# A change to a kernel

A Trainium2 kernel in Tile. Each change is traced through the code before it is run; then its result is given, and at the end why.

## The inputs

From the reference program:

~~~python
D_MODEL = 1024
BATCH = 1
SEQ = 256
DEPTH = 2
HEAD_DIM = 64
RET_HEADS = 4
FOX_HEADS = 4
RWKV_HEADS = 4
RET_W = RET_HEADS * HEAD_DIM
FOX_W = FOX_HEADS * HEAD_DIM
RWKV_W = RWKV_HEADS * HEAD_DIM
RET_CHUNK = 128
FOX_BLOCK = 128
ROPE_BASE = 10000.0
DECAY_LORA = 64
AAA_LORA = 64
GATE_LORA = 128
N_BRANCH = 3
D_FF = -(-(8 * D_MODEL) // (3 * 256)) * 256
NORM_EPS = 1e-6
RET_GN_EPS = 1e-5
RWKV_GN_EPS = 64e-5
RET_COLS = 4 * RET_W
FOX_COLS = 3 * FOX_W + FOX_HEADS
RWKV_COLS = 3 * RWKV_W + DECAY_LORA + AAA_LORA + GATE_LORA
GATE_COLS = N_BRANCH * D_MODEL
IN_COLS = RET_COLS + FOX_COLS + RWKV_COLS + GATE_COLS
kernel_name = "hybrid_retention_fox_rwkv7_gated_block"
_drawn_inputs = setup_inputs
def setup_inputs(seed: int = 0) -> dict:
    key = jax.random.key(seed)
    ks = jax.random.split(key, 32)
    f32 = jnp.float32
    nrm = lambda k, shape, s: (jax.random.normal(k, shape, f32) * s)
    L, D = DEPTH, D_MODEL
    return {
        "x": nrm(ks[0], (BATCH, SEQ, D), 1.0),
        "mix_norm": 1.0 + nrm(ks[1], (L, D), 0.02),
        "w_in": nrm(ks[2], (L, D, IN_COLS), D ** -0.5),
        "ret_gn": 1.0 + nrm(ks[3], (L, RET_W), 0.02),
        "fox_q_norm": 1.0 + nrm(ks[4], (L, HEAD_DIM), 0.02),
        "fox_k_norm": 1.0 + nrm(ks[5], (L, HEAD_DIM), 0.02),
        "fox_f_bias": 2.0 + nrm(ks[6], (L, FOX_HEADS), 0.5),
        "rwkv_mu": jax.random.uniform(ks[7], (L, RWKV_COLS), f32),
        "rwkv_w0": nrm(ks[8], (L, RWKV_W), 0.5),
        "rwkv_w2": nrm(ks[9], (L, DECAY_LORA, RWKV_W), 0.1),
        "rwkv_a0": nrm(ks[10], (L, RWKV_W), 0.1),
        "rwkv_a2": nrm(ks[11], (L, AAA_LORA, RWKV_W), 0.1),
        "rwkv_g2": nrm(ks[12], (L, GATE_LORA, RWKV_W), GATE_LORA ** -0.5),
        "rwkv_k_k": 0.85 + nrm(ks[13], (L, RWKV_W), 0.02),
        "rwkv_k_a": 1.0 + nrm(ks[14], (L, RWKV_W), 0.02),
        "rwkv_r_k": nrm(ks[15], (L, RWKV_W), 0.1),
        "rwkv_gn": 1.0 + nrm(ks[16], (L, RWKV_W), 0.02),
        "p_ret": nrm(ks[17], (L, RET_W, D), RET_W ** -0.5),
        "p_fox": nrm(ks[18], (L, FOX_W, D), FOX_W ** -0.5),
        "p_rwkv": nrm(ks[19], (L, RWKV_W, D), RWKV_W ** -0.5),
        "w_out": nrm(ks[20], (L, D, D), D ** -0.5),
        "ffn_norm": 1.0 + nrm(ks[21], (L, D), 0.02),
        "w_gate_up": nrm(ks[22], (L, D, 2 * D_FF), D ** -0.5),
        "w_down": nrm(ks[23], (L, D_FF, D), D_FF ** -0.5),
    }
def setup_inputs(seed=0):
    import zlib
    import numpy as np
    out = dict(_drawn_inputs(seed))
    spreads = {}
    factors = {'ret_gn': 6.434,
     'fox_q_norm': 8.0,
     'fox_k_norm': 8.0,
     'rwkv_k_k': 64.0,
     'rwkv_k_a': 5.611,
     'rwkv_gn': 6.255,
     'ffn_norm': 4.565}
    for name, (base, spread) in spreads.items():
        noise = np.random.default_rng([zlib.crc32(name.encode()), seed]).standard_normal(out[name].shape)
        drawn = base * np.exp(spread * noise) if base else spread * noise
        out[name] = __import__('jax').numpy.asarray(drawn.astype(out[name].dtype))
    for name, factor in factors.items():
        out[name] = (out[name] * factor).astype(out[name].dtype)
    return out
~~~

## The kernel

This version passes the check below. Parts that the changes do not touch are left out, as marked.

~~~python
from contextlib import ExitStack
import numpy as np
import concourse.bass as bass
import concourse.tile as tile
from concourse import mybir
F32 = mybir.dt.float32
F32R = mybir.dt.float32r
AF = mybir.ActivationFunctionType
ALU = mybir.AluOpType
AX = mybir.AxisListType
P = 128
T = 256
DM = 1024
KT = DM // P
DEPTH = 2
HD = 64
DFF = 2816
FT = DFF // P
C = 32
NC = T // C
NEG = 1e30
HALF_EXP = -0.5 * float(np.exp(-0.5))
def _consts():
# ... lines 24 to 36 left out
    lg = np.log1p(-np.exp2(-5.0 - np.arange(4, dtype=np.float64)))
# ... lines 38 to 45 left out
    tt = np.arange(C)
    d["gmask"] = np.concatenate([s[:, None] <= tt[None, :], s[:, None] < tt[None, :]], 1).astype(f)
    krow = (p // C) % 2 == 1
    d["keye"] = ((s[:, None] == tt[None, :]) & krow[:, None]).astype(f)
    d["vrow"] = (krow[:, None] / 64.0).astype(f)
    cols = [1e-6, 1e-6 * 0.5, 1e-5 * 0.5, 64e-5 * 0.5, 1.0, 10 * np.log(2.0), 0.0]
# ... lines 52 to 63 stand in the diff
P_OFF = {}
_o = 0
for _k, _n in PARAMS:
# ... lines 67 to 72 stand in the diff
    f = {k: np.asarray(v) for k, v in inp.items()}
    out = {}
# ... lines 75 to 81 stand in the diff
        cols = {
            "mixg": fm(f["mix_norm"][l], 8), "ffng": fm(f["ffn_norm"][l], 8), "mu": fm(f["rwkv_mu"][l], 8),
# ... lines 84 to 89 left out
        pr.append(np.concatenate([cols[k] for k, _ in PARAMS], 1))
# ... lines 91 to 98 left out
    win, wv = [], []
# ... lines 100 to 108 left out
    pp, wo, wg, wd = [], [], [], []
# ... lines 110 to 121 left out
class Kernel:
    def __init__(self, ctx, tc, d, depth=DEPTH, debug=None):
# ... lines 124 to 127 left out
        self.cp = e(tc.tile_pool(name="cp", bufs=1))
        self.raw = e(tc.tile_pool(name="raw", bufs=2))
        self.spl = e(tc.tile_pool(name="spl", bufs=4))
        self.xp = e(tc.tile_pool(name="xp", bufs=4))
        self.ps = e(tc.tile_pool(name="ps", bufs=4, space=bass.MemoryType.PSUM))
# ... lines 133 to 135 left out
        for j in range(4):
            t = self.xp.tile([P, 2, T], F32, tag="x", bufs=5, name=f"x0_{j}")
            nc.sync.dma_start(t, d["xt"][:, 2 * j:2 * j + 2, :])
# ... lines 139 to 157 stand in the diff
    def nm(self, s):
        self.uid += 1
        return f"{s}_{self.uid}"
    def blocks(self, src, n, width=P, per=8):
        nc = self.nc
        raw = self.raw.tile([P, 2080], F32, tag="raw", name=self.nm("raw"))
        nc.sync.dma_start(raw[:, :n * width], src)
        got = []
        for s in range(0, n, per):
            m = min(per, n - s)
            r = raw[:, s * width:(s + m) * width]
            hi = self.spl.tile([P, 1040], F32R, tag="whi", name=self.nm("whi"))
            lo = self.spl.tile([P, 1040], F32R, tag="wlo", name=self.nm("wlo"))
            nc.scalar.copy(hi[:, :m * width], r)
            nc.vector.tensor_tensor(out=lo[:, :m * width], in0=r, in1=hi[:, :m * width].bitcast(F32), op=ALU.subtract)
            for i in range(m):
                got.append((hi[:, i * width:(i + 1) * width], lo[:, i * width:(i + 1) * width]))
        return got
    def mm3(self, out, w, x, first, last):
        nc = self.nc
        (wh, wl), (xh, xl) = w, x
        nc.tensor.matmul(out, wh, xh, start=first, stop=False)
        nc.tensor.matmul(out, wh, xl, start=False, stop=False)
        nc.tensor.matmul(out, wl, xh, start=False, stop=last)
    def gemm_pair(self, src, xs):
        ps = self.ps.tile([P, 2, T], F32, tag="mm", name=self.nm("mm"))
# ... lines 184 to 192 left out
    def rsqrt(self, pool, tag, ss, scale, eps_half, shape, bufs=None):
        nc = self.nc
        z = pool.tile(shape, F32, tag=tag, bufs=bufs, name=self.nm("z"))
        y = pool.tile(shape, F32, tag=tag, bufs=bufs, name=self.nm("y"))
        u = pool.tile(shape, F32, tag=tag, bufs=bufs, name=self.nm("u"))
        nc.vector.tensor_scalar(out=z, in0=ss, scalar1=0.5 * scale, scalar2=eps_half, op0=ALU.mult, op1=ALU.add)
        nc.scalar.activation(y, z, AF.Ln, scale=2.0)
        nc.scalar.activation(y, y, AF.Exp, scale=-0.5)
        nc.scalar.activation(u, y, AF.Square)
        nc.vector.scalar_tensor_tensor(out=u, in0=u, scalar=-1.0, in1=z, op0=ALU.mult, op1=ALU.mult)
        nc.vector.scalar_tensor_tensor(out=y, in0=u, scalar=1.5, in1=y, op0=ALU.add, op1=ALU.mult)
        return y
    def split(self, pool, src, shape, tags, scale=None):
        nc = self.nc
        hi = pool.tile(shape, F32R, tag=tags[0], name=self.nm("hi"))
        lo = pool.tile(shape, F32R, tag=tags[1], name=self.nm("lo"))
        hf = hi.bitcast(F32)
        if scale is None:
            nc.scalar.copy(hi, src)
            nc.vector.tensor_tensor(out=lo, in0=src, in1=hf, op=ALU.subtract)
        else:
            nc.scalar.activation(hi, src, AF.Copy, scale=scale)
            nc.vector.scalar_tensor_tensor(out=lo, in0=src, scalar=scale, in1=hf, op0=ALU.mult, op1=ALU.subtract)
        return hi, lo
    def norm(self, l, gname, natural):
        nc = self.nc
        xs = []
        acc = self.xp.tile([P, 2, T], F32, tag="acc", bufs=1, name=self.nm("acc"))
        for j in range(4):
# ... lines 222 to 224 left out
            for i in range(2):
                g = self.prm(l, gname, 2 * j + i)
                nc.scalar.activation(hi[:, i, :], x[:, i, :], AF.Identity, scale=g)
                nc.vector.scalar_tensor_tensor(out=lo[:, i, :], in0=x[:, i, :], scalar=g,
                                               in1=hi[:, i, :].bitcast(F32), op0=ALU.mult, op1=ALU.subtract)
                xs.append((hi[:, i, :], lo[:, i, :]))
# ... lines 231 to 244 stand in the diff
            for t in range(2):
                nc.tensor.matmul(pn[:, t:t + 1], tot[:, t * P:(t + 1) * P], self.c["tri"][:, 0, P:P + 1], start=True, stop=True)
            rn = self.rsqrt(self.xp, "rn", pn, 1.0 / DM, 0.5e-6, [P, 2])
        return xs, rstd, rn
    def win(self, l, j, xs):
        return self.gemm_pair(self.d["win"][l, j], xs)
    def gemm_v(self, src, width, xs):
        ps = [self.ps.tile([P, width], F32, tag="mm", name=self.nm("mv")) for _ in range(2)]
# ... lines 253 to 263 left out
    def b2(self, ap):
        return ap.unsqueeze(1).broadcast_to([P, 2, T])
    def layer(self, l):
        tc, nc, d = self.tc, self.nc, self.d
        xs, rstd, rn = self.norm(l, "mixg", True)
# ... lines 269 to 302 stand in the diff
                mx += [(hi[:, i, :], lo[:, i, :]) for i in range(2)]
            for j in range(4):
                ps = self.gemm_pair(d["wo"][l, j], mx)
                x = self.xp.tile([P, 2, T], F32, tag="x", bufs=5, name=self.nm("x"))
# ... lines 307 to 312 stand in the diff
        hs = []
        with ExitStack() as st:
            e = st.enter_context
            hp = e(tc.tile_pool(name="hp", bufs=1))
            ft = e(tc.tile_pool(name="ft", bufs=3))
            for j in range(FT // 2):
                pg = self.gemm_pair(d["wg"][l, j, 0], xs)
                pu = self.gemm_pair(d["wg"][l, j, 1], xs)
# ... lines 321 to 327 left out
            for j in range(4):
# ... lines 329 to 331 left out
                x = self.xp.tile([P, 2, T], F32, tag="x", bufs=5, name=self.nm("x"))
                nc.gpsimd.tensor_tensor(out=x, in0=self.xt[j], in1=t, op=ALU.add)
                self.xt[j] = x
    def t512(self, name, dt=F32):
# ... lines 336 to 342 stand in the diff
        wg = self.t512("wg")
        dst = [r, k, v, wg]
        for j in range(4):
            ps = self.win(l, j, xs)
            pj = self.big.tile([P, 2, T + 1], F32, tag="pj", bufs=2, name=self.nm("pj"))
            nc.gpsimd.memset(pj[:, :, 0:1], 0.0)
            nc.vector.tensor_tensor(out=pj[:, :, 1:], in0=ps, in1=self.b2(rstd), op=ALU.mult)
            dd = self.t512("dd")
            nc.gpsimd.tensor_tensor(out=dd, in0=pj[:, :, 0:T], in1=pj[:, :, 1:], op=ALU.subtract)
            for i in range(2):
                m = 2 * j + i
                nc.vector.scalar_tensor_tensor(out=dst[j][:, i, :], in0=dd[:, i, :], scalar=self.prm(l, "mu", m),
                                               in1=pj[:, i, 1:], op0=ALU.mult, op1=ALU.add)
        return r, k, v, wg, rav
    @staticmethod
    def ch(ap):
        return ap.rearrange("p a (c t) -> p (a c) t", t=C)
    def rwkv(self, l, rw):
        nc, c = self.nc, self.c
        r, k, v, wg, rav = rw
# ... lines 363 to 374 stand in the diff
            nc.tensor.matmul(pa[:, i, :], w2a2[64:128, i * P:(i + 1) * P], wg[64:128, 0, :], start=True, stop=True)
        hb = sm.tile([P, 12], F32, name="hb")
        nc.gpsimd.tensor_scalar(out=hb[:, 0:4], in0=self.prm(l, "w0", 0, 4), scalar1=0.5, scalar2=None, op0=ALU.mult)
        nc.gpsimd.tensor_scalar(out=hb[:, 4:6], in0=self.prm(l, "ka", 0, 2), scalar1=0.5, scalar2=None, op0=ALU.mult)
        nc.gpsimd.tensor_scalar(out=hb[:, 6:8], in0=self.prm(l, "ka", 0, 2), scalar1=-0.5, scalar2=1.0, op0=ALU.mult, op1=ALU.add)
        tw, ta = self.t512("tw"), self.t512("ta")
        for i in range(2):
            nc.scalar.activation(tw[:, i, :], pw[:, i, :], AF.Tanh, scale=0.5, bias=hb[:, i:i + 1])
            nc.scalar.activation(ta[:, i, :], pa[:, i, :], AF.Tanh, scale=0.5, bias=hb[:, 2 + i:3 + i])
        pg = pt("pg")
        for i in range(2):
# ... lines 386 to 400 stand in the diff
        nc.scalar.activation(sq, kkr, AF.Square)
        pss = pt("pss")
        nc.tensor.matmul(fl(pss), c["bones"], fl(sq), start=True, stop=True)
        m, y, u = self.t512("m"), self.t512("y"), self.t512("u")
        nc.vector.tensor_scalar(out=m, in0=pss, scalar1=1e-24, scalar2=None, op0=ALU.max)
        nc.scalar.activation(y, m, AF.Ln, scale=float(2.0 ** 20))
        nc.scalar.activation(y, y, AF.Exp, scale=-0.5, bias=self.cc(5))
        nc.scalar.activation(u, y, AF.Square)
# ... lines 409 to 415 stand in the diff
        nc.vector.scalar_tensor_tensor(out=bk[:, :, 0:C], in0=ch(ka), scalar=0.5, in1=ch(pinv), op0=ALU.mult, op1=ALU.mult)
        k2 = self.t512("k2")
        for i in range(2):
            nc.scalar.activation(k2[:, i, :], ta[:, i, :], AF.Identity, scale=hb[:, 4 + i:5 + i], bias=hb[:, 6 + i:7 + i])
        nc.vector.tensor_tensor(out=k2, in0=k2, in1=k, op=ALU.mult)
        nc.vector.tensor_tensor(out=bk[:, :, C:2 * C], in0=ch(k2), in1=ch(pinv), op=ALU.mult)
        nc.vector.tensor_tensor(out=rav[:, :, 0:C], in0=ch(r), in1=pp[:, :, 1:], op=ALU.mult)
        nc.gpsimd.tensor_copy(rav[:, :, 2 * C:], ch(v))
        rs = self.t2.tile([P, 2, NC, C], F32, tag="t2", name=self.nm("rs"))
        r4 = rav.rearrange("p (a c) x -> p a c x", a=2)
# ... lines 426 to 431 stand in the diff
        pb = pt("pb")
# ... lines 433 to 478 stand in the diff
                        s = slice(h * 64, h * 64 + 64)
                        src = rav[s, a * NC + q, 32:96] if which == 0 else bk[s, a * NC + q, :]
                        nc.tensor.matmul(ptr[s, q, :], src, idn[s, s], start=True, stop=True)
                if which == 0:
# ... lines 483 to 553 stand in the diff
        pv = pt("pv")
        nc.tensor.matmul(fl(pv), c["bones"], fl(ysq), start=True, stop=True)
        rsd = self.rsqrt(self.t2, "t2", pv, 1.0 / HD, 0.5 * 64e-5, [P, 2, T])
        yn = self.t512("yn")
        for a in range(2):
            nc.vector.scalar_tensor_tensor(out=yn[:, a, :], in0=py[:, a].rearrange("p c t -> p (c t)"),
                                           scalar=self.prm(l, "rgn", a), in1=rsd[:, a, :], op0=ALU.mult, op1=ALU.mult)
# ... lines 561 to 573 stand in the diff
        for t in range(2):
# ... lines 575 to 581 stand in the diff
        big, sm = self.big, self.sm
        fl = lambda t: t.rearrange("p a t -> p (a t)")
        pt = lambda n, shape: self.ps.tile(shape, F32, tag="fr", bufs=1, name=self.nm(n))
        na, lf = sm.tile([P, 2, 4], F32, name="na"), sm.tile([P, 2, 4], F32, name="lf")
# ... lines 586 to 590 left out
        for t in range(2):
            nc.tensor.matmul(pc[0:4, :], lf[:, t, :], c["tri"][:, t, :], start=t == 0, stop=t == 1)
        crow = sm.tile([4, T], F32, name="crow")
# ... lines 594 to 600 stand in the diff
        nc.tensor.matmul(pq[:, 1, :], c["tri"][:, 0, P:T], lf[:, 0, :], start=True, stop=False)
# ... lines 602 to 607 stand in the diff
        nc.tensor.matmul(fl(pk), c["bones"], fl(sq), start=True, stop=True)
        rk = self.rsqrt(self.t2, "t2", pk, 1.0 / HD, 0.5e-6, [P, 2, T])
        gqk = sm.tile([P, 1], F32, name="gqk")
        nc.vector.tensor_tensor(out=gqk, in0=self.prm(l, "fq"), in1=self.prm(l, "fk"), op=ALU.mult)
# ... lines 612 to 615 left out
        for t in range(2):
            for a in range(2):
# ... lines 618 to 628 stand in the diff
                nc.tensor.matmul(pl[:, 0:n], q[s, a, t * P:(t + 1) * P], k[s, a, 0:n], start=True, stop=True)
                bias = self.sm.tile([P, T], F32, tag="fbias", bufs=2, name=self.nm("fbias"))
                nc.vector.scalar_tensor_tensor(out=bias[:, 0:n], in0=ck[:, h, 0:n], scalar=cq[:, t, h:h + 1],
                                               in1=c["foxmask"][:, T - n:T], op0=ALU.subtract, op1=ALU.add)
# ... lines 633 to 643 left out
            for b in range(t + 1):
                px = self.ps.tile([P, 4, P], F32, tag="fr", bufs=1, name=self.nm("px"))
                for h in range(4):
                    nc.tensor.transpose(px[:, h, :], lg[:, h, b * P:(b + 1) * P], c["ident"])
                if b == 0:
# ... lines 649 to 654 stand in the diff
            vs = slice(h * 64, h * 64 + 64)
            nc.tensor.matmul(py[s, a, 0:P], v[:, 0, vs], pT0[:, h, 0:P], start=True, stop=True)
# ... lines 657 to 690 stand in the diff
            nc.vector.scalar_tensor_tensor(out=v[:, t], in0=vm[:, t].unsqueeze(2).broadcast_to([P, 4, 64]),
                                           scalar=-1.0 / HD, in1=v[:, t], op0=ALU.mult, op1=ALU.add)
        sg = self.t512("rsg")
        nc.scalar.activation(sg, g, AF.Tanh, scale=0.5)
# ... lines 695 to 715 stand in the diff
        pv = self.ps.tile([P, 2, T], F32, tag="fr", bufs=1, name=self.nm("pvr"))
        nc.tensor.matmul(fl(pv), c["bones"], fl(sq), start=True, stop=True)
        rs = self.rsqrt(self.t2, "t2", pv, 1.0 / HD, 0.5e-5, [P, 2, T])
        for a in range(2):
# ... lines 720 to 726 stand in the diff
            o = self.t512("dbg")
# ... lines 728 to 753 left out
~~~

## The check

Each version is built for the chip and then run in the instruction-level simulator with its race detector on. The run must end, and the outputs must be finite and agree with the reference within bounds. A version can fail by a data race, a semaphore race, a deadlock, NaN or inf, wrong values, a read of memory that it has not written, or a refusal by the build. The simulator fills memory that was never written with NaN and refuses most reads of bytes that still belong to an earlier tile. Tile gives a tile its slot at its first write; tiles of one tag take their slots in the order in which the code first writes them, while other ready work may be reordered; a deadlock over slots is found when the kernel is built.

## Change 1, to the kernel above

~~~diff
--- before.py
+++ after.py
@@ -52,12 +52,16 @@
     d["cc"] = np.broadcast_to(np.array(cols, f)[None, :], (P, len(cols)))
     return {k: np.ascontiguousarray(v.reshape(P, -1), dtype=f) for k, v in d.items()}
 CONSTS = _consts()
-C_SHAPE = {"tri": (2, T), "retmask": (4, T), "tinit": (8, C)}
+C_SHAPE = {"tri": (2, T), "retmask": (4, T), "tinit": (8, C), "smask": (2, T)}
+FETCHED = ("retmask", "cos", "sin", "tinit", "smask")
+C_ORDER = [k for k in CONSTS if k not in FETCHED] + list(FETCHED)
 C_OFF = {}
 _o = 0
-for _k, _v in CONSTS.items():
-    C_OFF[_k] = (_o, _v.shape[1])
-    _o += _v.shape[1]
+for _k in C_ORDER:
+    C_OFF[_k] = (_o, CONSTS[_k].shape[1])
+    _o += CONSTS[_k].shape[1]
+    if _k == C_ORDER[-len(FETCHED) - 1]:
+        C_RES = _o
 C_TOT = _o
 PARAMS = [("mixg", 8), ("ffng", 8), ("mu", 8), ("w0", 2), ("a0", 2), ("kk", 2), ("ka", 2), ("rk", 2),
           ("rgn", 2), ("retgn", 2), ("fq", 1), ("fk", 1), ("fb", 4), ("w2a2", 256), ("g2", 256)]
@@ -67,6 +71,7 @@
     P_OFF[_k] = (_o, _n)
     _o += _n
 P_TOT = _o
+P_RES = P_OFF["w2a2"][0]
 N_IN = 21
 W_PAIRS = {"win": 8, "wout": 8}
 def pack_inputs(inp, depth=DEPTH):
@@ -75,7 +80,7 @@
     def fm(a, n):
         return a.reshape(n, P).T
     out["xt"] = np.ascontiguousarray(f["x"][0].T.reshape(KT, P, T).transpose(1, 0, 2))
-    out["const"] = np.concatenate([CONSTS[k] for k in CONSTS], 1)
+    out["const"] = np.concatenate([CONSTS[k] for k in C_ORDER], 1)
     pr = []
     for l in range(depth):
         fb = np.broadcast_to(f["fox_f_bias"][l][None, :], (P, 4))
@@ -139,19 +144,25 @@
             self.xt.append(t)
         self.par = []
         for l in range(depth):
-            t = self.cp.tile([P, P_TOT], F32, name=f"par{l}")
-            nc.sync.dma_start(t, d["par"][l])
+            t = self.cp.tile([P, P_RES], F32, name=f"par{l}")
+            nc.sync.dma_start(t, d["par"][l, :, 0:P_RES])
             self.par.append(t)
-        con = self.cp.tile([P, C_TOT], F32, name="con")
-        nc.sync.dma_start(con, d["const"])
+        con = self.cp.tile([P, C_RES], F32, name="con")
+        nc.sync.dma_start(con, d["const"][:, 0:C_RES])
         self.c = {}
         for k, (o, n) in C_OFF.items():
+            if k in FETCHED:
+                continue
             v = con[:, o:o + n]
             if k in C_SHAPE:
                 v = v.rearrange("p (a b) -> p a b", a=C_SHAPE[k][0])
             self.c[k] = v
         cc = self.c["cc"]
         self.cc = lambda i: cc[:, i:i + 1]
+    def dc(self, k):
+        o, n = C_OFF[k]
+        v = self.d["const"][:, o:o + n]
+        return v.rearrange("p (a b) -> p a b", a=C_SHAPE[k][0]) if k in C_SHAPE else v
     def prm(self, l, k, i=0, n=1):
         o, w = P_OFF[k]
         return self.par[l][:, o + i:o + i + n]
@@ -231,14 +242,14 @@
             if j == 0:
                 nc.scalar.activation(acc, x, AF.Square)
             else:
-                sq = self.xp.tile([P, 2, T], F32, tag="sq", bufs=2, name=self.nm("sq"))
+                sq = self.xp.tile([P, 2, T], F32, tag="sq", bufs=1, name=self.nm("sq"))
                 nc.scalar.activation(sq, x, AF.Square)
                 nc.vector.tensor_tensor(out=acc, in0=acc, in1=sq, op=ALU.add)
         tot = self.xp.tile([P, T], F32, tag="tot", bufs=1, name=self.nm("tot"))
         nc.vector.tensor_tensor(out=tot, in0=acc[:, 0, :], in1=acc[:, 1, :], op=ALU.add)
         pss = self.ps.tile([P, T], F32, tag="mm", name=self.nm("pss"))
         nc.tensor.matmul(pss, self.c["tri"][:, 0, P:], tot, start=True, stop=True)
-        rstd = self.rsqrt(self.xp, "rs", pss, 1.0 / DM, 0.5e-6, [P, T])
+        rstd = self.rsqrt(self.xp, "rs", pss, 1.0 / DM, 0.5e-6, [P, T], 3)
         rn = None
         if natural:
             pn = self.ps.tile([P, 2], F32, tag="mm", name=self.nm("pn"))
@@ -269,34 +280,10 @@
         with ExitStack() as st:
             e = st.enter_context
             self.big = e(tc.tile_pool(name="big", bufs=1))
-            self.t2 = e(tc.tile_pool(name="t2", bufs=16))
+            self.t2 = e(tc.tile_pool(name="t2", bufs=13))
             self.sm = e(tc.tile_pool(name="sm", bufs=1))
-            rw = self.rwkv_in(l, xs, rstd)
-            fx = self.fox_in(l, xs, rstd, rn)
-            rt = self.ret_in(l, xs, rstd, rn)
-            yr = self.rwkv(l, rw)
-            yf = self.fox(l, fx)
-            yt = self.ret(l, rt)
-            merged = []
-            for b, y in ((0, yt), (1, yf), (2, yr)):
-                w = None
-                for j in range(4):
-                    ps = self.win(l, 9 + 4 * b + j, xs)
-                    g = self.big.tile([P, 2, T], F32, tag="gate", bufs=4, name=self.nm("gate"))
-                    nc.vector.tensor_tensor(out=g, in0=ps, in1=self.b2(rstd), op=ALU.mult)
-                    nc.scalar.activation(g, g, AF.Tanh, scale=0.5)
-                    if w is None:
-                        w = self.blocks(d["pp"][l, b], 16)
-                    ps = self.ps.tile([P, 2, T], F32, tag="mm", name=self.nm("pp"))
-                    for m in range(2):
-                        for k in range(2):
-                            self.mm3(ps[:, m, :], w[(2 * j + m) * 2 + k], (y[0][:, k, :], y[1][:, k, :]), k == 0, k == 1)
-                    o = self.t512("mg") if b == 0 else g
-                    nc.vector.scalar_tensor_tensor(out=o, in0=g, scalar=1.0, in1=ps, op0=ALU.add, op1=ALU.mult)
-                    if b:
-                        nc.gpsimd.tensor_tensor(out=merged[j], in0=merged[j], in1=g, op=ALU.add)
-                    else:
-                        merged.append(o)
+            self.mixers(l, xs, rstd, rn)
+            merged = self.merged
             mx = []
             for j in range(4):
                 hi, lo = self.split(self.t2, merged[j], [P, 2, T], ("t2", "t2"), scale=0.5)
@@ -307,6 +294,67 @@
                 nc.vector.tensor_tensor(out=x, in0=self.xt[j], in1=ps, op=ALU.add)
                 self.xt[j] = x
         self.ffn(l)
+    def mixers(self, l, xs, rstd, rn):
+        self.y = [None] * 3
+        self.merged = []
+        self.need = None
+        rw = self.rwkv_in(l, xs, rstd)
+        clock = {"gemm": 0.0, "rwkv": 0.0}
+        run = {"gemm": self.gemms(l, xs, rstd, rn), "rwkv": self.rwkv(l, rw)}
+        self.start = []
+        def step(n):
+            try:
+                clock[n] += next(run[n])
+            except StopIteration:
+                del run[n], clock[n]
+            for m, g in self.start:
+                run[m], clock[m] = g, clock["gemm"]
+            self.start = []
+        while run:
+            n = min(clock, key=clock.get)
+            if n == "gemm" and self.need is not None and self.need in run:
+                n = self.need
+            step(n)
+    def gemms(self, l, xs, rstd, rn):
+        nc, d = self.nc, self.d
+        fx = []
+        self.need = None
+        for _ in self.fox_in(l, xs, rstd, rn, fx):
+            yield 6.0
+        self.start.append(("fox", self.fox(l, fx)))
+        rt = []
+        for _ in self.ret_in(l, xs, rstd, rn, rt):
+            yield 6.0
+        self.start.append(("ret", self.ret(l, rt)))
+        yield 0.0
+        gates = []
+        for b in (0, 1, 2):
+            for j in range(4):
+                ps = self.win(l, 9 + 4 * b + j, xs)
+                g = self.big.tile([P, 2, T], F32, tag="gate", bufs=8, name=self.nm("gate"))
+                nc.vector.tensor_tensor(out=g, in0=ps, in1=self.b2(rstd), op=ALU.mult)
+                nc.scalar.activation(g, g, AF.Tanh, scale=0.5)
+                gates.append(g)
+                yield 6.5
+            if b == 0:
+                continue
+            for bb in ((0, 1) if b == 1 else (2,)):
+                self.need = ("ret", "fox", "rwkv")[bb]
+                yield 0.0
+                self.need = None
+                y = self.y[bb]
+                w = self.blocks(d["pp"][l, bb], 16)
+                for j in range(4):
+                    ps = self.ps.tile([P, 2, T], F32, tag="mm", name=self.nm("pp"))
+                    for m in range(2):
+                        for k in range(2):
+                            self.mm3(ps[:, m, :], w[(2 * j + m) * 2 + k], (y[0][:, k, :], y[1][:, k, :]), k == 0, k == 1)
+                    g = gates[4 * bb + j]
+                    nc.vector.scalar_tensor_tensor(out=g, in0=g, scalar=1.0, in1=ps, op0=ALU.add, op1=ALU.mult)
+                    if bb:
+                        nc.gpsimd.tensor_tensor(out=gates[j], in0=gates[j], in1=g, op=ALU.add)
+                yield 6.5
+        self.merged = gates[:4]
     def ffn(self, l):
         tc, nc, d = self.tc, self.nc, self.d
         xs, rstd, _ = self.norm(l, "ffng", False)
@@ -336,7 +384,7 @@
         return self.t2.tile([P, 2, T], dt, tag="t2", name=self.nm(name))
     def rwkv_in(self, l, xs, rstd):
         nc = self.nc
-        rav = self.big.tile([P, 2 * NC, 96], F32, tag="q6", bufs=2, name="rav")
+        rav = self.big.tile([P, 2 * NC, 96], F32, tag="q6", bufs=1, name=self.nm("rav"))
         r = self.t512("r")
         k = self.t512("k")
         v = self.t512("v")
@@ -363,12 +411,15 @@
         big, sm = self.big, self.sm
         pt = lambda n: self.ps.tile([P, 2, T], F32, tag="rw", bufs=2, name=self.nm(n))
         ch = self.ch
+        fl = lambda t: t.rearrange("p a t -> p (a t)")
         xw = sm.tile([P, T], F32, name="xw")
         nc.scalar.activation(xw[:64, :], wg[0:64, 0, :], AF.Tanh)
         sg = sm.tile([P, T], F32, name="sg")
         nc.scalar.activation(sg, wg[:, 1, :], AF.Tanh, scale=0.5)
         nc.vector.tensor_scalar(out=sg, in0=sg, scalar1=0.5, scalar2=0.5, op0=ALU.mult, op1=ALU.add)
-        w2a2, g2 = self.prm(l, "w2a2", 0, 256), self.prm(l, "g2", 0, 256)
+        lora = self.t512("lora")
+        nc.sync.dma_start(fl(lora), self.d["par"][l, :, P_RES:])
+        w2a2, g2 = lora[:, 0, :], lora[:, 1, :]
         pw, pa = pt("pw"), pt("pa")
         for i in range(2):
             nc.tensor.matmul(pw[:, i, :], w2a2[0:64, i * P:(i + 1) * P], xw[0:64, :], start=True, stop=True)
@@ -386,15 +437,18 @@
             nc.tensor.matmul(pg[:, i, :], g2[:, i * P:(i + 1) * P], sg, start=True, stop=True)
         g = self.t512("g")
         nc.scalar.copy(g, pg)
+        yield 4.0
         nc.vector.tensor_scalar(out=tw, in0=tw, scalar1=1.0, scalar2=None, op0=ALU.add)
         sc = self.t512("sc")
-        fl = lambda t: t.rearrange("p a t -> p (a t)")
-        nc.vector.tensor_tensor_scan(out=fl(sc), data0=c["smask"], data1=fl(tw), initial=0.0, op0=ALU.mult, op1=ALU.add)
+        smask = self.t512("smask")
+        nc.sync.dma_start(smask, self.dc("smask"))
+        nc.vector.tensor_tensor_scan(out=fl(sc), data0=fl(smask), data1=fl(tw), initial=0.0, op0=ALU.mult, op1=ALU.add)
         pp = big.tile([P, 2 * NC, C + 1], F32, name="pdec")
         nc.gpsimd.memset(pp[:, :, 0:1], 1.0)
         nc.scalar.activation(pp[:, :, 1:], ch(sc), AF.Exp, scale=HALF_EXP)
         pinv = self.t512("pinv")
         nc.scalar.activation(pinv, sc, AF.Exp, scale=-HALF_EXP)
+        yield 4.0
         kkr, sq = self.t512("kkr"), self.t512("kksq")
         for i in range(2):
             nc.scalar.activation(kkr[:, i, :], k[:, i, :], AF.Identity, scale=self.prm(l, "kk", i))
@@ -409,7 +463,8 @@
         nc.vector.scalar_tensor_tensor(out=u, in0=u, scalar=-0.5, in1=m, op0=ALU.mult, op1=ALU.mult)
         nc.vector.scalar_tensor_tensor(out=y, in0=u, scalar=1.5, in1=y, op0=ALU.add, op1=ALU.mult)
         nc.vector.tensor_tensor(out=kkr, in0=kkr, in1=y, op=ALU.mult)
-        bk = big.tile([P, 2 * NC, 2 * C], F32, tag="q4", bufs=9, name=self.nm("bk"))
+        yield 8.0
+        bk = big.tile([P, 2 * NC, 2 * C], F32, tag="q4", bufs=7, name=self.nm("bk"))
         nc.vector.scalar_tensor_tensor(out=rav[:, :, C:2 * C], in0=ch(kkr), scalar=-1.0, in1=pp[:, :, 0:C], op0=ALU.mult, op1=ALU.mult)
         ka = self.t512("ka")
         nc.vector.scalar_tensor_tensor(out=ka, in0=ta, scalar=1.0, in1=kkr, op0=ALU.add, op1=ALU.mult)
@@ -426,6 +481,7 @@
         p4 = pp.rearrange("p (a c) x -> p a c x", a=2)
         pend = p4[:, :, 0:NC - 1, C:C + 1].broadcast_to([P, 2, NC - 1, C])
         nc.gpsimd.tensor_tensor(out=rs[:, :, 1:, :], in0=r4[:, :, 1:, 0:C], in1=pend, op=ALU.mult)
+        yield 6.0
         rkk = self.t512("rkk")
         for i in range(2):
             nc.vector.scalar_tensor_tensor(out=rkk[:, i, :], in0=r[:, i, :], scalar=self.prm(l, "rk", i), in1=k2[:, i, :], op0=ALU.mult, op1=ALU.mult)
@@ -433,46 +489,34 @@
         nc.tensor.matmul(fl(pb), c["bones"], fl(rkk), start=True, stop=True)
         bon = self.t512("bon")
         nc.vector.tensor_tensor(out=bon, in0=v, in1=pb, op=ALU.mult)
-        gg = big.tile([P, 2 * NC, 96], F32, tag="q6", bufs=2, name="gg")
-        nc.gpsimd.tensor_copy(gg[:, :, 64:96], c["keye"].unsqueeze(1).broadcast_to([P, 2 * NC, C]))
+        yield 3.0
+        gg = big.tile([P, 2 * NC, 160], F32, name="gg")
+        nc.gpsimd.tensor_copy(gg[:, :, 128:160], c["keye"].unsqueeze(1).broadcast_to([P, 2 * NC, C]))
         for a in range(2):
             pgm = self.ps.tile([P, NC, 64], F32, tag="rw", bufs=2, name=self.nm("pgm"))
             for q in range(NC):
                 for h in range(2):
                     s = slice(h * 64, h * 64 + 64)
                     nc.tensor.matmul(pgm[s, q, :], bk[s, a * NC + q, :], rav[s, a * NC + q, 0:64], start=True, stop=True)
-            nc.vector.tensor_tensor(out=gg[:, a * NC:(a + 1) * NC, 0:64], in0=pgm,
+            nc.vector.tensor_tensor(out=gg[:, a * NC:(a + 1) * NC, 64:128], in0=pgm,
                                     in1=c["gmask"].unsqueeze(1).broadcast_to([P, NC, 64]), op=ALU.mult)
+        yield 8.0
         d1 = self.dr.tile([2, 2 * NC, C, C], F32, name=f"d1_{l}")
         d2 = self.dr.tile([32, C, C], F32, name=f"d2_{l}")
         for h in range(2):
-            nc.sync.dma_start(d1[h].rearrange("q s t -> s q t"), gg[h * 64:h * 64 + 32, :, 32:64])
-        lt = big.tile([P, C, C], F32, tag="q4", bufs=9, name=self.nm("lt"))
+            nc.sync.dma_start(d1[h].rearrange("q s t -> s q t"), gg[h * 64:h * 64 + 32, :, 96:128])
+        lt = big.tile([P, C, C], F32, tag="q4", bufs=7, name=self.nm("lt"))
         d1f = d1.rearrange("h q s t -> (h q) (s t)")
         for g4 in range(4):
             nc.sync.dma_start(lt[g4 * 32:(g4 + 1) * 32].rearrange("p s t -> p (s t)"), d1f)
         nc.gpsimd.memset(lt.rearrange("p s t -> p (s t)")[:, 0:C * C:C + 1], 1.0)
         ti = big.tile([P, 8, C], F32, name="ti")
-        nc.gpsimd.tensor_copy(ti, c["tinit"])
-        tmp = big.tile([P, 8, C], F32, name="ttmp")
-        for i in range(1, C):
-            n = i + 1
-            nc.vector.tensor_tensor(out=tmp[:, :, 0:n], in0=ti[:, :, 0:n],
-                                    in1=lt[:, 0:n, i].unsqueeze(1).broadcast_to([P, 8, n]), op=ALU.mult)
-            nc.vector.tensor_reduce(out=ti[:, :, i], in_=tmp[:, :, 0:n], axis=AX.X, op=ALU.add)
-        for g4 in range(4):
-            nc.sync.dma_start(d2[:, g4 * 8:(g4 + 1) * 8, :].rearrange("q c j -> q (c j)"),
-                              ti[g4 * 32:(g4 + 1) * 32].rearrange("p c j -> p (c j)"))
-        tt = big.tile([P, 2 * NC, 64], F32, tag="q4", bufs=9, name=self.nm("tt"))
-        nc.gpsimd.memset(tt, 0.0)
-        nc.gpsimd.tensor_copy(tt[:, :, C:], c["keye"].unsqueeze(1).broadcast_to([P, 2 * NC, C]))
-        for h in range(2):
-            nc.sync.dma_start(tt[h * 64:h * 64 + 32, :, 0:C], d2[h * 16:(h + 1) * 16].rearrange("q c j -> c q j"))
+        nc.sync.dma_start(ti, self.dc("tinit"))
         idn = c["ident"]
-        avn = big.tile([P, 2 * NC, 64], F32, tag="q4", bufs=9, name=self.nm("avn"))
-        bkn = big.tile([P, 2 * NC, 64], F32, tag="q4", bufs=9, name=self.nm("bkn"))
-        for a in range(2):
-            for which in range(2):
+        ma = big.tile([P, 2 * NC, 128], F32, tag="q8", bufs=2, name=self.nm("ma"))
+        for which in range(2):
+            for a in range(2):
+                qs = slice(a * NC, (a + 1) * NC)
                 ptr = self.ps.tile([P, NC, 64], F32, tag="rw", bufs=2, name=self.nm("ptr"))
                 for q in range(NC):
                     for h in range(2):
@@ -483,71 +527,94 @@
                     mean = sm.tile([P, NC], F32, tag="mean", bufs=2, name=self.nm("mean"))
                     nc.vector.tensor_reduce(out=mean, in_=ptr, axis=AX.X, op=ALU.add)
                     nc.vector.tensor_scalar(out=mean, in0=mean, scalar1=c["vrow"], scalar2=None, op0=ALU.mult)
-                    nc.vector.tensor_tensor(out=avn[:, a * NC:(a + 1) * NC, :], in0=ptr,
+                    nc.vector.tensor_tensor(out=ma[:, qs, 64:128], in0=ptr,
                                             in1=mean.unsqueeze(2).broadcast_to([P, NC, 64]), op=ALU.subtract)
                 else:
-                    nc.scalar.copy(bkn[:, a * NC:(a + 1) * NC, :], ptr)
-        mvv = big.tile([P, 2 * NC, 64], F32, tag="q4", bufs=9, name=self.nm("mvv"))
-        u0v = big.tile([P, 2 * NC, 64], F32, tag="q4", bufs=9, name=self.nm("u0v"))
+                    nc.scalar.copy(gg[:, qs, 0:64], ptr)
+            yield 4.0
         for a in range(2):
+            qs = slice(a * NC, (a + 1) * NC)
             pm = self.ps.tile([P, NC, 64], F32, tag="rw", bufs=2, name=self.nm("pm"))
             for q in range(NC):
                 for h in range(2):
                     s = slice(h * 64, h * 64 + 64)
                     s2 = slice(h * 64 + 32, h * 64 + 64)
-                    nc.tensor.matmul(pm[s, q, :], gg[s2, a * NC + q, 32:96], avn[s2, a * NC + q, :], start=True, stop=True,
+                    nc.tensor.matmul(pm[s, q, :], gg[s2, a * NC + q, 96:160], ma[s2, a * NC + q, 64:128], start=True, stop=True,
                                      tile_position=(h * 64 + 32, h * 64))
-            nc.scalar.copy(mvv[:, a * NC:(a + 1) * NC, :], pm)
-        for a in range(2):
-            pu = self.ps.tile([P, NC, 64], F32, tag="rw", bufs=2, name=self.nm("pu"))
-            for q in range(NC):
+            nc.scalar.copy(ma[:, qs, 0:64], pm)
+        tt = big.tile([P, 2 * NC, 64], F32, tag="q4", bufs=7, name=self.nm("tt"))
+        nc.gpsimd.memset(tt, 0.0)
+        nc.gpsimd.tensor_copy(tt[:, :, C:], c["keye"].unsqueeze(1).broadcast_to([P, 2 * NC, C]))
+        yield 3.0
+        tmp = big.tile([P, 8, C], F32, name="ttmp")
+        for i in range(1, C):
+            n = i + 1
+            for g4 in range(2):
+                cs = slice(4 * g4, 4 * g4 + 4)
+                nc.vector.tensor_tensor(out=tmp[:, cs, 0:n], in0=ti[:, cs, 0:n],
+                                        in1=lt[:, 0:n, i].unsqueeze(1).broadcast_to([P, 4, n]), op=ALU.mult)
+            for g4 in range(2):
+                cs = slice(4 * g4, 4 * g4 + 4)
+                nc.vector.tensor_reduce(out=ti[:, cs, i], in_=tmp[:, cs, 0:n], axis=AX.X, op=ALU.add)
+            if i % 6 == 0:
+                yield 4.0
+        for g4 in range(4):
+            nc.sync.dma_start(d2[:, g4 * 8:(g4 + 1) * 8, :].rearrange("q c j -> q (c j)"),
+                              ti[g4 * 32:(g4 + 1) * 32].rearrange("p c j -> p (c j)"))
+        for h in range(2):
+            nc.sync.dma_start(tt[h * 64:h * 64 + 32, :, 0:C], d2[h * 16:(h + 1) * 16].rearrange("q c j -> c q j"))
+        yield 6.0
+        uw = big.tile([P, 2 * NC, 128], F32, tag="q8", bufs=2, name=self.nm("uw"))
+        for i in range(0, 2 * NC, 4):
+            pu = self.ps.tile([P, 4, 128], F32, tag="rw", bufs=2, name=self.nm("pu"))
+            for q in range(4):
                 for h in range(2):
                     s = slice(h * 64, h * 64 + 64)
-                    nc.tensor.matmul(pu[s, q, :], tt[s, a * NC + q, :], mvv[s, a * NC + q, :], start=True, stop=True)
-            nc.scalar.copy(u0v[:, a * NC:(a + 1) * NC, :], pu)
-        wt = big.tile([P, 2, NC, 64], F32, tag="q4", bufs=9, name=self.nm("wt"))
-        nc.gpsimd.memset(wt, 0.0)
-        pwt = self.ps.tile([P, 2, NC, C], F32, tag="rw", bufs=2, name=self.nm("pwt"))
-        for a in range(2):
-            for q in range(1, NC):
+                    nc.tensor.matmul(pu[s, q, :], tt[s, i + q, :], ma[s, i + q, :], start=True, stop=True)
+            nc.scalar.copy(uw[:, i:i + 4, :], pu)
+        yield 4.0
+        ar = big.tile([P, 2, NC, 96], F32, tag="q6", bufs=1, name=self.nm("ar"))
+        for q0, q1 in ((1, 5), (5, NC)):
+            for a in range(2):
+                pa = self.ps.tile([P, q1 - q0, 96], F32, tag="rw", bufs=2, name=self.nm("par"))
+                for q in range(q0, q1):
+                    i = a * NC + q
+                    for h in range(2):
+                        s = slice(h * 64, h * 64 + 64)
+                        s2 = slice(h * 64, h * 64 + 32)
+                        nc.tensor.matmul(pa[s, q - q0, :], uw[s2, i, 64:128], gg[s2, i, 0:96], start=True, stop=True,
+                                         tile_position=(h * 64, h * 64))
+                nc.vector.tensor_tensor(out=ar[:, a, q0:q1, :], in0=pa, op=ALU.mult,
+                                        in1=p4[:, a, q0 - 1:q1 - 1, C:C + 1].broadcast_to([P, q1 - q0, 96]))
+        nc.vector.tensor_tensor(out=ar[:, :, 1:, 64:96], in0=ar[:, :, 1:, 64:96], in1=rs[:, :, 1:, :], op=ALU.add)
+        yield 4.0
+        S = [[None] * NC for _ in range(2)]
+        for q in range(NC - 1):
+            for a in range(2):
+                i = a * NC + q
+                pS = self.ps.tile([P, 64], F32, tag="rw", bufs=2, name=self.nm("pS"))
                 for h in range(2):
                     s = slice(h * 64, h * 64 + 64)
-                    s2 = slice(h * 64, h * 64 + 32)
-                    nc.tensor.matmul(pwt[s, a, q, :], avn[s2, a * NC + q, :], tt[s2, a * NC + q, 0:C], start=True, stop=True,
-                                     tile_position=(h * 64, h * 64))
-        nc.vector.tensor_tensor(out=wt[:, :, 1:, 0:C], in0=pwt[:, :, 1:, :], in1=pend, op=ALU.mult)
+                    nc.tensor.matmul(pS[s, :], gg[s, i, 0:64], uw[s, i, 0:64], start=True, stop=q == 0)
+                    if q:
+                        nc.tensor.matmul(pS[s, :], ar[s, a, q, 0:64], S[a][q - 1][s, :], start=False, stop=True)
+                ns = sm.tile([P, 64], F32, tag="S", bufs=14, name=self.nm("S"))
+                if q == 0:
+                    nc.vector.tensor_copy(ns, pS)
+                else:
+                    nc.vector.scalar_tensor_tensor(out=ns, in0=S[a][q - 1], scalar=pp[:, i - 1, C:C + 1], in1=pS, op0=ALU.mult, op1=ALU.add)
+                S[a][q] = ns
+            yield 1.5
         py = self.ps.tile([P, 2, NC, C], F32, tag="ry", bufs=1, name=self.nm("py"))
-        S = [None, None]
         for q in range(NC):
             for a in range(2):
-                i = a * NC + q
-                if q == 0:
-                    uv = u0v[:, i, :]
-                else:
-                    pu = self.ps.tile([P, 64], F32, tag="rw", bufs=2, name=self.nm("pu"))
-                    for h in range(2):
-                        s = slice(h * 64, h * 64 + 64)
-                        nc.tensor.matmul(pu[s, :], wt[s, a, q, :], S[a][s, :], start=True, stop=True)
-                    uv = sm.tile([P, 64], F32, tag="uv", bufs=4, name=self.nm("uv"))
-                    nc.vector.tensor_tensor(out=uv, in0=u0v[:, i, :], in1=pu, op=ALU.add)
-                if q < NC - 1:
-                    pS = self.ps.tile([P, 64], F32, tag="rw", bufs=2, name=self.nm("pS"))
-                    for h in range(2):
-                        s = slice(h * 64, h * 64 + 64)
-                        nc.tensor.matmul(pS[s, :], bkn[s, i, :], uv[s, :], start=True, stop=True)
-                    ns = sm.tile([P, 64], F32, tag="S", bufs=5, name=self.nm("S"))
-                    if q == 0:
-                        nc.vector.tensor_copy(ns, pS)
-                    else:
-                        nc.vector.scalar_tensor_tensor(out=ns, in0=S[a], scalar=pp[:, i - 1, C:C + 1], in1=pS, op0=ALU.mult, op1=ALU.add)
-                else:
-                    ns = None
                 for h in range(2):
                     s = slice(h * 64, h * 64 + 64)
-                    nc.tensor.matmul(py[s, a, q, :], uv[s, :], gg[s, i, 0:C], start=True, stop=q == 0)
+                    i = a * NC + q
+                    nc.tensor.matmul(py[s, a, q, :], uw[s, i, 0:64], gg[s, i, 64:96], start=True, stop=q == 0)
                     if q:
-                        nc.tensor.matmul(py[s, a, q, :], S[a][s, :], rs[s, a, q, :], start=False, stop=True)
-                S[a] = ns
+                        nc.tensor.matmul(py[s, a, q, :], S[a][q - 1][s, :], ar[s, a, q, 64:96], start=False, stop=True)
+        yield 2.0
         pyf = py.rearrange("p a c t -> p (a c t)")
         ysq = self.t512("ysq")
         nc.scalar.activation(fl(ysq), pyf, AF.Square)
@@ -561,13 +628,14 @@
         nc.vector.tensor_tensor(out=yn, in0=yn, in1=bon, op=ALU.add)
         nc.vector.tensor_tensor(out=yn, in0=yn, in1=g, op=ALU.mult)
         self.dbg("rwkv", l, yn)
-        return self.split(self.t2, yn, [P, 2, T], ("t2", "t2"))
-    def fox_in(self, l, xs, rstd, rn):
+        self.y[2] = self.split(self.t2, yn, [P, 2, T], ("t2", "t2"))
+    def fox_in(self, l, xs, rstd, rn, got):
         nc = self.nc
         q, k = self.t512("fq"), self.t512("fk")
         for j, t in ((4, q), (5, k)):
             ps = self.win(l, j, xs)
             nc.vector.tensor_tensor(out=t, in0=ps, in1=self.b2(rstd), op=ALU.mult)
+            yield
         pv = self.gemm_v(self.d["wv"][l, :, 0:KT * 260], 260, xs)
         v = self.t512("fv")
         z = self.sm.tile([P, 2, 4], F32, name="fz")
@@ -575,7 +643,8 @@
             nc.scalar.activation(v[:, t, :], pv[t][:, 0:256], AF.Copy, scale=rn[:, t:t + 1])
             nc.vector.scalar_tensor_tensor(out=z[:, t, :], in0=pv[t][:, 256:260], scalar=rn[:, t:t + 1],
                                            in1=self.prm(l, "fb", 0, 4), op0=ALU.mult, op1=ALU.add)
-        return q, k, v, z
+        got += [q, k, v, z]
+        yield
     def fox(self, l, fx):
         nc, c = self.nc, self.c
         q, k, v, z = fx
@@ -594,7 +663,7 @@
         nc.scalar.copy(crow, pc[0:4, :])
         dc = self.dr.tile([4, T], F32, name=f"dc_{l}")
         nc.sync.dma_start(dc, crow)
-        ck = big.tile([P, 4, T], F32, tag="q4", bufs=9, name=self.nm("ck"))
+        ck = big.tile([P, 4, T], F32, tag="q4", bufs=7, name=self.nm("ck"))
         nc.sync.dma_start(ck.rearrange("p h t -> p (h t)"), dc.rearrange("h t -> (h t)").partition_broadcast(P))
         pq = pt("pcq", [P, 2, 4])
         nc.tensor.matmul(pq[:, 0, :], c["tri"][:, 0, 0:P], lf[:, 0, :], start=True, stop=True)
@@ -602,6 +671,7 @@
         nc.tensor.matmul(pq[:, 1, :], c["tri"][:, 1, P:T], lf[:, 1, :], start=False, stop=True)
         cq = sm.tile([P, 2, 4], F32, name="cq")
         nc.vector.tensor_copy(cq, pq)
+        yield 4.0
         sq = self.t512("fsq")
         nc.scalar.activation(sq, k, AF.Square)
         pk = pt("pk", [P, 2, T])
@@ -618,11 +688,12 @@
                 nc.tensor.matmul(pn[:, t, a, :], sq2[:, a, t * P:(t + 1) * P], c["sel"], start=True, stop=True)
         rq = self.rsqrt(sm, "rq", pn, 1.0 / HD, 0.5e-6, [P, 2, 2, 2], 3)
         nc.vector.tensor_scalar(out=rq, in0=rq, scalar1=HD ** -0.5, scalar2=None, op0=ALU.mult)
-        pT0 = big.tile([P, 4, T], F32, tag="q4", bufs=9, name=self.nm("pT0"))
+        yield 8.0
+        pT0 = big.tile([P, 4, T], F32, tag="q4", bufs=7, name=self.nm("pT0"))
         pT1 = self.t2.tile([P, 4, P], F32, tag="t2", name=self.nm("pT1"))
         for t in range(2):
             n = P * (t + 1)
-            lg = big.tile([P, 4, T], F32, tag="q4", bufs=9, name=self.nm("lg"))
+            lg = big.tile([P, 4, T], F32, tag="q4", bufs=7, name=self.nm("lg"))
             for h in range(4):
                 a, s = h // 2, slice((h % 2) * 64, (h % 2) * 64 + 64)
                 pl = self.ps.tile([P, T], F32, tag="fr", bufs=1, name=self.nm("pl"))
@@ -649,6 +720,7 @@
                     nc.scalar.copy(pT0[:, :, t * P:(t + 1) * P], px)
                 else:
                     nc.scalar.copy(pT1, px)
+            yield 10.0
         py = self.ps.tile([P, 2, T], F32, tag="fr", bufs=1, name=self.nm("pyf"))
         for h in range(4):
             a, s = h // 2, slice((h % 2) * 64, (h % 2) * 64 + 64)
@@ -657,34 +729,41 @@
             nc.tensor.matmul(py[s, a, P:T], v[:, 0, vs], pT0[:, h, P:T], start=True, stop=False)
             nc.tensor.matmul(py[s, a, P:T], v[:, 1, vs], pT1[:, h, :], start=False, stop=True)
         self.dbg("fox", l, py)
-        return self.split(self.t2, py, [P, 2, T], ("t2", "t2"))
-    def ret_in(self, l, xs, rstd, rn):
+        self.y[1] = self.split(self.t2, py, [P, 2, T], ("t2", "t2"))
+    def ret_in(self, l, xs, rstd, rn, got):
         nc = self.nc
-        qk = self.big.tile([P, 4, T], F32, tag="q4", bufs=9, name=self.nm("rqk"))
+        qk = self.big.tile([P, 4, T], F32, tag="q4", bufs=7, name=self.nm("rqk"))
         for j in (6, 7):
             ps = self.win(l, j, xs)
             nc.vector.tensor_tensor(out=qk[:, 2 * (j - 6):2 * (j - 6) + 2, :], in0=ps, in1=self.b2(rstd), op=ALU.mult)
+            yield
         g = self.t512("rg")
         ps = self.win(l, 8, xs)
         nc.vector.tensor_tensor(out=g, in0=ps, in1=self.b2(rstd), op=ALU.mult)
+        yield
         pv = self.gemm_v(self.d["wv"][l, :, KT * 260:], 256, xs)
         v = self.t2.tile([P, 2, 4, 64], F32, tag="t2", name=self.nm("rv"))
         for t in range(2):
             nc.scalar.activation(v[:, t].rearrange("p h d -> p (h d)"), pv[t], AF.Copy, scale=rn[:, t:t + 1])
-        return qk, g, v
+        got += [qk, g, v]
+        yield
     def ret(self, l, rt):
         nc, c = self.nc, self.c
         qk, g, v = rt
         big, sm = self.big, self.sm
         fl = lambda t: t.rearrange("p a t -> p (a t)")
         b4 = lambda ap: ap.unsqueeze(1).broadcast_to([P, 4, T])
-        sw = big.tile([P, 4, T], F32, tag="q4", bufs=9, name=self.nm("rsw"))
+        sw = big.tile([P, 4, T], F32, tag="q4", bufs=7, name=self.nm("rsw"))
         for i in range(4):
             o = (i ^ 1) * 32
             nc.sync.dma_start(sw[i * 32:i * 32 + 32], qk[o:o + 32])
-        nc.gpsimd.tensor_tensor(out=qk, in0=qk, in1=b4(c["cos"]), op=ALU.mult)
-        nc.vector.tensor_tensor(out=sw, in0=sw, in1=b4(c["sin"]), op=ALU.mult)
+        cs = self.t512("cs")
+        nc.sync.dma_start(cs[:, 0, :], self.dc("cos"))
+        nc.sync.dma_start(cs[:, 1, :], self.dc("sin"))
+        nc.gpsimd.tensor_tensor(out=qk, in0=qk, in1=b4(cs[:, 0, :]), op=ALU.mult)
+        nc.vector.tensor_tensor(out=sw, in0=sw, in1=b4(cs[:, 1, :]), op=ALU.mult)
         nc.vector.tensor_tensor(out=qk, in0=qk, in1=sw, op=ALU.add)
+        yield 6.0
         vm = sm.tile([P, 2, 4], F32, name="vm")
         nc.vector.tensor_reduce(out=vm, in_=v, axis=AX.X, op=ALU.add)
         for t in range(2):
@@ -695,21 +774,25 @@
         nc.vector.scalar_tensor_tensor(out=g, in0=sg, scalar=1.0, in1=g, op0=ALU.add, op1=ALU.mult)
         gh = sm.tile([P, 2], F32, name="rgh")
         nc.gpsimd.tensor_scalar(out=gh, in0=self.prm(l, "retgn", 0, 2), scalar1=0.5, scalar2=None, op0=ALU.mult)
-        sc = big.tile([P, 4, T], F32, tag="q4", bufs=9, name=self.nm("rsc"))
+        sc = big.tile([P, 4, T], F32, tag="q4", bufs=7, name=self.nm("rsc"))
         sc1 = self.t2.tile([P, 4, P], F32, tag="t2", name=self.nm("rsc1"))
+        rmask = big.tile([P, 4, T], F32, tag="q4", bufs=7, name=self.nm("rmask"))
+        nc.sync.dma_start(rmask, self.dc("retmask"))
         for h in range(4):
             a, s = h // 2, slice((h % 2) * 64, (h % 2) * 64 + 64)
             ps = self.ps.tile([P, 384], F32, tag="fr", bufs=1, name=self.nm("psc"))
             nc.tensor.matmul(ps[:, 0:T], qk[s, 2 + a, 0:P], qk[s, a, :], start=True, stop=True)
             nc.tensor.matmul(ps[:, T:], qk[s, 2 + a, P:T], qk[s, a, P:T], start=True, stop=True)
-            nc.vector.tensor_tensor(out=sc[:, h, :], in0=ps[:, 0:T], in1=c["retmask"][:, h, :], op=ALU.mult)
-            nc.vector.tensor_tensor(out=sc1[:, h, :], in0=ps[:, T:], in1=c["retmask"][:, h, 0:P], op=ALU.mult)
+            nc.vector.tensor_tensor(out=sc[:, h, :], in0=ps[:, 0:T], in1=rmask[:, h, :], op=ALU.mult)
+            nc.vector.tensor_tensor(out=sc1[:, h, :], in0=ps[:, T:], in1=rmask[:, h, 0:P], op=ALU.mult)
+            yield 3.0
         py = self.ps.tile([P, 2, T], F32, tag="fr", bufs=1, name=self.nm("pyr"))
         for h in range(4):
             a, s = h // 2, slice((h % 2) * 64, (h % 2) * 64 + 64)
             nc.tensor.matmul(py[s, a, 0:P], v[:, 0, h, :], sc[:, h, 0:P], start=True, stop=True)
             nc.tensor.matmul(py[s, a, P:T], v[:, 0, h, :], sc[:, h, P:T], start=True, stop=False)
             nc.tensor.matmul(py[s, a, P:T], v[:, 1, h, :], sc1[:, h, :], start=False, stop=True)
+        yield 4.0
         y, sq = self.t512("ry"), self.t512("rsq")
         nc.scalar.activation(sq, py, AF.Square)
         nc.scalar.copy(y, py)
@@ -720,7 +803,7 @@
             nc.vector.scalar_tensor_tensor(out=y[:, a, :], in0=y[:, a, :], scalar=gh[:, a:a + 1], in1=rs[:, a, :], op0=ALU.mult, op1=ALU.mult)
         nc.vector.tensor_tensor(out=y, in0=y, in1=g, op=ALU.mult)
         self.dbg("ret", l, y)
-        return self.split(self.t2, y, [P, 2, T], ("t2", "t2"))
+        self.y[0] = self.split(self.t2, y, [P, 2, T], ("t2", "t2"))
     def dbg(self, name, l, t):
         ap = self.debug.get((name, l))
         if ap is not None:
~~~

### Trace

1. Hunks in order.
- `C_ORDER`, `C_RES`, `P_RES`, `dc`: five constants and `w2a2`/`g2` leave the resident tiles and are fetched by DMA.
- `norm`: `sq` bufs 1, `rs` bufs 3.
- `layer`: `t2` 16 to 13; mixers become generators stepped by `clock`; tag `gate` gets 8 slots for 12 tiles.
- `rwkv`: `q6` 2 to 1, `q4` 9 to 7, `gg` 160 wide, new `q8` tiles `ma`/`uw`, new `ar`, state loop split from output loop, `S` 14 slots.
- `fox`, `ret`: yields, fetched `cs` and `rmask`, results left in `self.y`.

2. Constants. `C_ORDER` puts the five fetched names last, and `C_RES` is taken after the last resident one. `pack_inputs` concatenates in the same `C_ORDER`, so offsets match. `smask` fed a scan beside `fl(tw)`, hence 512 columns, the shape of `[P,2,T]`. `par[l, :, P_RES:]` is 256+256 columns, filling `lora`; its halves are `w2a2` and `g2` in PARAMS order. Every printed reader of a removed name was changed. Lines left out might name one; nothing printed shows that.

3. SBUF, bytes per partition. Removed: constants 2304*4 = 9216; parameters 2*512*4 = 4096; `t2` 6144; `q4` 8192; `q6` 6144; `sq` 2048; `rs` one slot of 1024; `uv` 1024. Sum 37888. Added: `gg` 10240; `q8` 2*8192 = 16384; `gate` 4*2048 = 8192; `S` 9*256 = 2304. Sum 37120. The net is 768 less, so the space need does not grow.

4. PSUM slots: `mm` 4, `rw` 2, `fr` 1, `ry` 1, eight banks. `pu` is 4*128*4 = 2048 bytes, exactly a bank; `par` is at most 4*96*4 = 1536. Both stay within the one-bank limit on a matmul output that the Trainium skill's PSUM page gives.

5. Scheduler by hand. gemm: 0 (fq), 6 (fk), 12 (fv), 18 (first rqk; fox starts at 24), 24, 30 (rg), 36 (rv), 42 (ret starts at 42), 42 (first gate), then 48.5, 55, 61.5. rwkv runs at 0, 4, 8, 16, 22, 25, 33, 37, 41, 44, 48 and so on. fox runs at 24, 28, 36, 46, 56 and ends. ret runs at 42, 48, 51, 54, 57, then 60 and 64.

6. Is the single `fr` slot held across a yield? In `ret`, `pyr` is written, then comes `yield 4.0`, and only then `nc.scalar.activation(sq, py, AF.Square)`. A fox tile traced in between could close a cycle: `pyf` would wait for `pyr`, while `rsq`, which frees `pyr`, would queue behind fox's split tiles in `t2`. The dates decide: `pyr` is written in the step at 60, and fox's last step runs at 56. `self.need` cannot alter this, since gemm sets it only after eight gates, beyond 90. Every other `fr` tile is consumed before its yield, so the cycle does not arise, in either layer.

7. `t2` with 13 slots, counting tiles whose last access lies later. At 8: r, k, v, ta, g, pinv, fq, fk are 8; `kkr`, `kksq`, `m`, `y`, `u` make 13 even if none of the five is released. At 16: with fv, r, k, v, ta, g, pinv, fq, fk, kkr are 10, plus `ka`, `k2`, `rs` = 13, with `kkr` and `ka` already dying. At 48: g, fq, fk, fv, rs, bon, rg, rv, pT1, sc1 are 10, plus `rsg`. The end of `ret` holds g, bon, rs, two of fox's results, rg, ry, rsq and three of rsqrt: 11. The tail needs eight `mx` tiles. No first write depends on a release that comes after it.

8. `q4` with 7. Order: bk, rqk, ck, lt, pT0, lg, tt fill seven. `rsw` is eighth, and bk died in the ptr step at 37. Second `lg`: rqk, ck, lt, pT0, tt, rsw remain, six. `rsc` and `rmask`: rsw, ck and both lg have had their last reads traced, leaving rqk, lt, pT0, tt. `q6`: `ar` replaces `rav`, whose last reader is the ptr transpose at 33. `q8` has exactly two tiles.

9. `gate`: tiles 8 to 11 reuse slots after `gates[j] += g` with g = gates[4..7], which is traced before the `b == 2` wins. gates[0..3] survive as `merged` and are split with scale 0.5 as before. `need` would step ret, fox or rwkv, if still running, to exhaustion before `self.y[bb]` is read.

10. Algebra. `gg` is transposed bk at 0:64, old columns 0:32 at 64:96, old 32:64 at 96:128, keye at 128:160. `d1` reads 96:128 and `pm` reads 96:160: the same data. `uw` = tt^T[mvv | avn]; rows 0:32 of its right half are T^T a, because `tt` columns 0:32 are zero in the lower rows. `par` gives W^T[B | G], times the previous chunk's decay. Then `pS` = B^T u0 + ar^T S, which is the old update expanded. For output, `S^T ar[..., 64:96]` with `rs` added equals old S^T rs plus the u correction. Chunk q = 1 uses p4[0], q = 7 uses p4[6]; S gets 7*2 = 14 tiles. `py` at q = 7 reads S[a][6].

11. Unwritten bytes? `ar` at q = 0 is never written; the add starts at `1:` and every matmul read sits under `if q`. `gg` is filled over 0:160 before `pS`; `ma` 0:64 by `pm`, 64:128 by the ptr pass, before `pu`; `tt` gets memset, keye, then the two DMAs. `ti` is fully loaded by DMA before the recurrence.

12. Accumulation. By the Trainium skill's PSUM page, a `first_mm` clears the flags of the whole bank in its quadrants. In `py` each start matmul with q > 0 is followed at once by its accumulating partner before the next group in that bank; TensorE instructions on one bank keep queue order under the tile framework, and the partners of `pS` lie on separate quadrants per h. The open groups stay one at a time.

13. The recurrence is split in two halves of `ti` and `tmp`; each reduction over 0:n reads only its own half, so for i = 1, 16 and 31 the values match the unsplit loop. Engines: `ar` takes one PSUM input on VectorE, and GpSimd adds touch only SBUF.

14. Weighing. No fault was followed to a failure. The riskiest new access is `pyr` held across `yield 4.0` in the one-slot `fr` tag, closed by fox's final step falling at clock 56, before 60. The residual risk lies in the tight `t2` count of 13 and in left-out lines. The forecast is that the version passes.

Verdict before the run: it passes the check (chance of passing: 83 in 100).

### Result

The version passed the check.

## Why change 1 passed

A near version was refused by the build:

~~~text
ValueError: Not enough space for pool "sm" with 9.125 kb per partition, max_allocated=0 in MemoryType.SB. There was 4.03125 kb per partition left
  Pool allocated at kernel.py:283
  line 830, in kernel: build(tc, d)
  line 814, in build: with ExitStack() as ctx:
~~~

From that version to this one:

~~~diff
--- before.py
+++ after.py
@@ -72,4 +72,5 @@
     _o += _n
 P_TOT = _o
+P_RES = P_OFF["w2a2"][0]
 N_IN = 21
 W_PAIRS = {"win": 8, "wout": 8}
@@ -144,6 +145,6 @@
         self.par = []
         for l in range(depth):
-            t = self.cp.tile([P, P_TOT], F32, name=f"par{l}")
-            nc.sync.dma_start(t, d["par"][l])
+            t = self.cp.tile([P, P_RES], F32, name=f"par{l}")
+            nc.sync.dma_start(t, d["par"][l, :, 0:P_RES])
             self.par.append(t)
         con = self.cp.tile([P, C_RES], F32, name="con")
@@ -280,5 +281,5 @@
             e = st.enter_context
             self.big = e(tc.tile_pool(name="big", bufs=1))
-            self.t2 = e(tc.tile_pool(name="t2", bufs=14))
+            self.t2 = e(tc.tile_pool(name="t2", bufs=13))
             self.sm = e(tc.tile_pool(name="sm", bufs=1))
             self.mixers(l, xs, rstd, rn)
@@ -411,4 +412,5 @@
         pt = lambda n: self.ps.tile([P, 2, T], F32, tag="rw", bufs=2, name=self.nm(n))
         ch = self.ch
+        fl = lambda t: t.rearrange("p a t -> p (a t)")
         xw = sm.tile([P, T], F32, name="xw")
         nc.scalar.activation(xw[:64, :], wg[0:64, 0, :], AF.Tanh)
@@ -416,5 +418,7 @@
         nc.scalar.activation(sg, wg[:, 1, :], AF.Tanh, scale=0.5)
         nc.vector.tensor_scalar(out=sg, in0=sg, scalar1=0.5, scalar2=0.5, op0=ALU.mult, op1=ALU.add)
-        w2a2, g2 = self.prm(l, "w2a2", 0, 256), self.prm(l, "g2", 0, 256)
+        lora = self.t512("lora")
+        nc.sync.dma_start(fl(lora), self.d["par"][l, :, P_RES:])
+        w2a2, g2 = lora[:, 0, :], lora[:, 1, :]
         pw, pa = pt("pw"), pt("pa")
         for i in range(2):
@@ -439,5 +443,4 @@
         smask = self.t512("smask")
         nc.sync.dma_start(smask, self.dc("smask"))
-        fl = lambda t: t.rearrange("p a t -> p (a t)")
         nc.vector.tensor_tensor_scan(out=fl(sc), data0=fl(smask), data1=fl(tw), initial=0.0, op0=ALU.mult, op1=ALU.add)
         pp = big.tile([P, 2 * NC, C + 1], F32, name="pdec")
~~~

The easiest place to break was the per-partition SBUF total. Change 1 adds 37120 bytes: the wider `gg` 10240, two `q8` tiles 16384, four more `gate` slots 8192 and nine more `S` slots 2304. It frees 37888, so the need falls by 768.

The near version lacked one of the freed items whole and one of the three freed `t2` slots. That version kept `self.cp.tile([P, P_TOT], F32, name=f"par{l}")`, which holds `w2a2` and `g2` for both layers (2 × 512 × 4 = 4096 bytes), and `bufs=14` in `t2`, one 2048-byte slot more. Together they are 6144 bytes, or 6 KiB. The message asks 9.125 KiB for `sm` with 4.03125 left, a shortage of 5.09375 KiB. Removing 6 KiB covers it with 928 bytes to spare.

The lines that keep it right are `t = self.cp.tile([P, P_RES], F32, name=f"par{l}")` and `bufs=13`. `lora` needs no new space, because `self.t512` takes one of the 13 shared slots. The deciding rule comes from the message: the last pool must fit in what the others leave. The slot sizes come from the code. The pass shows that 13 slots do not deadlock the build.

On a chip. No chip run of this version is shown, and a pass in the simulator leaves that open.

The trace in hindsight. The forecast was right. Step 3 decided it: its 37888 and 37120 recount correctly, and the near message is consistent with them. 37120 minus 37888 plus the 6144 kept makes 5376 bytes of growth against a 5216-byte shortage, which implies 160 bytes spare before the change; no printed figure checks that remainder.

Step 8 is false in "lt, pT0, lg, tt": the transposes that fill `pT0` read `lg`, so `lg` is written first. The same seven tiles result. It also counts `rsw` among the tiles that remain at the second `lg`, although its last read is traced in `ret`'s step at 42. Step 7 likewise overcounts at 48: the last reads of `fq` and `fk` are the `pl` matmuls of fox's step at 46, so eight tiles plus `rsg` are live, not ten plus `rsg`. Both slips are on the safe side and leave the slot verdicts standing.

The pass settles the doubts about `pyr` in `fr` and the 13 `t2` slots as build deadlocks. Step 2 allowed that left-out lines might still name a removed constant; the pass settles that too.

To carry over. When a change widens some SBUF tiles and moves constants or parameters out of resident tiles, add up slot bytes per tag on both sides. Then check that the fetched copies land in slots already counted and that the reduced slot count still covers the live tiles.
